# A change to a kernel

A Trainium2 kernel in raw Bass. Each change is traced through the code before it is run; then its result is given, and at the end why.

## The inputs

From the reference program:

~~~python
D_MODEL = 1024
BATCH = 1
SEQ = 256
DEPTH = 2
GRID_W = 64
CTX_LEN = 256
HEAD_DIM = 64
N_HEADS_A = 8
N_KV_A = 2
N_HEADS_B = 8
N_HEADS_C = 8
N_KV_C = 2
MIX_WIDTH = HEAD_DIM * (N_HEADS_A + N_HEADS_B + N_HEADS_C)
Q_BLOCK = 128
NB_ROWS = 8
NB_COLS = 16
WINDOW = 128
ROPE_THETA = 10000.0
EPS = 1e-6
IN_SIZES = (
    N_HEADS_A * HEAD_DIM, N_KV_A * HEAD_DIM, N_KV_A * HEAD_DIM,
    N_HEADS_B * HEAD_DIM, N_HEADS_B * HEAD_DIM, N_HEADS_B * HEAD_DIM,
    N_HEADS_C * HEAD_DIM, N_KV_C * HEAD_DIM, N_KV_C * HEAD_DIM,
    MIX_WIDTH,
)
IN_WIDTH = sum(IN_SIZES)
NSA_HEADS = 8
NSA_KV_GROUPS = 2
NSA_REP = NSA_HEADS // NSA_KV_GROUPS
CMP_LEN = 32
CMP_STRIDE = 16
CMP_HIDDEN = 128
SEL_BLOCK = 64
SEL_TOPK = 16
WINDOW_2 = 512
MOBA_HEADS = 8
MOBA_BLOCK = 256
MOBA_TOPK = 3
D_FF = 2816
NEG = -1e30
TINY = 1e-30
FORCE_BONUS = 1e4
NSA_WIDTH = NSA_HEADS * HEAD_DIM
NSA_KV_WIDTH = NSA_KV_GROUPS * HEAD_DIM
MOBA_WIDTH = MOBA_HEADS * HEAD_DIM
def setup_inputs(seed=0):
    out = dict(first_inputs(seed))
    for name, value in second_inputs(seed + 1).items():
        if name != "x":
            out[name + "_2"] = value
    return out
def setup_inputs(seed=0):
    import zlib
    import numpy as np
    out = dict(_drawn_inputs(seed))
    spreads = {}
    factors = {'q_norm_a': 8.0,
     'k_norm_a': 8.0,
     'rpb_b': 8.0,
     'sink_c': 8.0,
     'ffn1_norm_2': 8.0,
     'mix_norm_2': 8.0,
     'cmpk_pos_2': 8.0,
     'cmpv_pos_2': 12.953,
     'ffn2_norm_2': 8.0,
     'final_norm_2': 31.999}
    for name, (base, spread) in spreads.items():
        noise = np.random.default_rng([zlib.crc32(name.encode()), seed]).standard_normal(out[name].shape)
        drawn = base * np.exp(spread * noise) if base else spread * noise
        out[name] = __import__('jax').numpy.asarray(drawn.astype(out[name].dtype))
    for name, factor in factors.items():
        out[name] = (out[name] * factor).astype(out[name].dtype)
    return out
~~~

## The kernel

This version passes the check below. Parts that the changes do not touch are left out, as marked.

~~~python
from contextlib import ExitStack
from dataclasses import asdict, dataclass
import numpy as np
import concourse.bass as bass
from concourse import mybir
F32 = mybir.dt.float32
F32R = mybir.dt.float32r
ACT = mybir.ActivationFunctionType
ALU = mybir.AluOpType
AX = mybir.AxisListType
P = 128
D = 1024
KT = D // P
T = 256
TT = T // P
HD = 64
# ... lines 17 to 19 left out
GRID_W = 64
NB_ROWS, NB_COLS = 8, 16
# ... lines 22 to 70 left out
        of = [token_tiles(m, j, ctx) for j in pairs_of(m)]
# ... lines 72 to 104 left out
    one = {}
    at = dict.fromkeys(COUNTED, 0)
# ... lines 107 to 114 left out
    two = {}
    start = dict(at)
    for s in block2_stages():
        s.at = dict(at)
        two[s.name] = s
# ... lines 120 to 125 left out
def tick_tables():
    of_panel, of_step = {}, {}
    for s in [*ONE.values(), *TWO.values()]:
        p, q, t = s.at["panels"], s.at["steps"], s.at["ticks"]
        if s.name.startswith("down"):
# ... lines 131 to 136 left out
            continue
# ... lines 138 to 161 left out
def turn_slots(m, nq):
    if m == "B":
        slots = [[], [], [], []]
    elif m == "C":
        slots = [[("q", 2), ("q", 3)], [("k", 0), ("k", 1)], [("q", 0), ("q", 1)], []]
        slots = slots if nq == 4 else [slots[2], slots[1], [], []]
    elif nq == 4:
# ... lines 169 to 186 left out
for _name, _n in (("ones", P), ("sel", 2), ("eps", 1), ("ident", P),
# ... lines 188 to 206 left out
def program(nc, ctx, xin, smallg, small1, small2, consts, rpb, weights, out):
    def sb(name, cols, dt=F32):
        return ctx.enter_context(nc.sbuf_tensor(name, [P, cols], dt))
    def sem(name):
        return ctx.enter_context(nc.semaphore(name))
# ... lines 212 to 246 left out
    psum = ctx.enter_context(nc.psum_tensor("bank", [P, 8 * 512], F32))
    banks = [psum[:, i * 512:(i + 1) * 512] for i in range(8)]
    def const(name, rows=slice(0, P)):
        a, b = CONST[name]
        return cst[rows, a:b]
    ident, ones, eps = const("ident"), const("ones"), const("eps")
# ... lines 253 to 282 left out
    scores, negmax, exped, normed = sem("scores"), sem("negmax"), sem("exped"), sem("probs_normed")
    probT, probT_out, pv = sem("probs_turned"), sem("probs_turned_out"), sem("values_added")
    omul, uhi, usplit = sem("heads_gated"), sem("u_hi_ready"), sem("u_split_ready")
# ... lines 286 to 293 left out
    gates_in, compress_in = sem("branch_gate_weights_in"), [sem(f"compression_weights_in{j}") for j in range(2)]
    last_latents, xl_ready, xc_ready = sem("last_latents_projected"), sem("latents_scaled"), sem("ctx_scaled")
    inv_cols, scale_rows, inva_ready = sem("token_inverses"), sem("token_inverses_over_rows"), sem("latent_inverses_copied")
    pool_tile, q_roped = sem("latents_normed_by_gpsimd"), sem("queries_roped")
    folded, fold_out = sem("column_groups_added"), sem("added_groups_read")
    gate_last, gate_tanh, gate_last_out = sem("gate_last_quarter"), sem("gate_last_tanh"), sem("gate_last_quarter_out")
    x_weighted = sem("residual_weighted")
# ... lines 301 to 306 stand in the diff
        loaded[0]: (0, 16), loaded[1]: (0, 16), gates_in: (16, 0), compress_in[0]: (16, 0), compress_in[1]: (48, 0),
        hi_ready: (2 * (L["panels"] - len(PLAIN)), 4), lo_ready: (2 * (L["panels"] - len(PLAIN)), 4),
        folded: (3, 0), fold_out: (3, 0),
        tick: (L["ticks"], 2), tile_done: (L["tiles"], 0), freed: (L["steps"], 2),
        sqa_ready: (4 * L["norms"], 0), acca_ready: (L["norms"], 0), std_ready: (L["norms"], 0), suma_done: (L["norms"], 0), pool_chain: (2 * (L["norms"] - 1), 0),
        rs_ready: (3, 0), rcol_turned: (1, 0), rcol_ready: (1, 0),
        table_in: (FT, 1), hid_gated: (2 * FT, 2), xhi_ready: (8 * L["norms"], 0), x_split: (8 * L["norms"], 0),
        small2_in: (1, 0), turned: (L["turns"], 0), turn_out: (L["turns"], 0), turn_hi: (L["turns"] - 2, 0),
        scores: (L["units"], 0), negmax: (L["units"], 0), exped: (L["units"], 0), normed: (L["units"], 0),
        probT: (L["groups"], 0), probT_out: (L["groups"], 0), pv: (L["groups"], 0),
        omul: (L["pairs"], 0), uhi: (L["pairs"], 0), usplit: (L["pairs"], 0), roped: (4, 0),
# ... lines 318 to 325 left out
    def now(s, n):
        if Place.layer is not None:
            n = n + Place.layer * grows[s][0]
        if Place.turn is not None and grows[s][1]:
            n = n + Place.turn * grows[s][1]
        return n
    class Chain:
        def __init__(self, s):
            self.s, self.n = s, 0
        def next(self):
            self.n += 1
            return now(self.s, self.n)
# ... lines 338 to 387 left out
    def step_main(s):
        return psum[:, 1024 * (s % 2):1024 * (s % 2) + 1024].rearrange("p (c t) -> p c t", c=2)[:, :, 0:T]
    def step_rest(s):
        return psum[:, 1024 * (s % 2):1024 * (s % 2) + 1024].rearrange("p (c t) -> p c t", c=2)[:, :, T:2 * T]
# ... lines 392 to 409 left out
    class Step:
# ... lines 411 to 413 left out
        pair: int
        first: bool
        last: bool
        deferred: list
# ... lines 418 to 426 left out
        one = bias[:, a:a + T]
# ... lines 428 to 431 left out
        one = bias[:, BIASES:BIASES + P]
# ... lines 433 to 436 left out
        steps, pairs = [], []
# ... lines 438 to 525 left out
        _, _, heads, tiles = head_part(j, wctx)
# ... lines 527 to 531 left out
    def mask_at(c):
        return [(c, P, HD, 256), (c + HD, HD, 2 * HD, 384)]
    def stat(u, field, n):
        a = (u % 8) * 8 + field
        return stats[:, a:a + n]
    def stat2(g, field, n):
        one = stat(2 * g, field, 1)
        return bass.AP(one.tensor, one.offset, [list(one.ap[0]), [8, 2], [1, n]])
# ... lines 540 to 546 stand in the diff
    def turn_bank(b):
        return banks[4 + b % 3]
    def probs(u):
        return work[:, (u % 4) * 512:(u % 4) * 512 + 512]
    def probsT(g):
        return tok[:, PT0 + (g % 2) * 1024:PT0 + (g % 2) * 1024 + 1024]
    def by_head(ap, c, n):
        return ap.rearrange("p (e q) -> p e q", e=2)[:, :, c:c + n]
# ... lines 555 to 574 left out
    def gate_of(blk, pair):
        i, c = pair
        return gates[:, i * 512 + c * T:i * 512 + c * T + T]
    def u_of(part, blk, pair):
        i, c = pair
# ... lines 580 to 584 left out
    def _(sp):
# ... lines 586 to 608 left out
        for layer in range(LAYERS):
            Place.layer = layer
            first = layer * L["panels"]
            for i, n in enumerate(RAWS):
# ... lines 613 to 616 left out
                sp.dma_start(raw_of(m, 0, PAN), weights[first + m]).then_inc(landed(m)[0], 16)
                if m == cmp0:
                    sp.dma_start(gates[:, 1792:1792 + KT * 32], weights[first + NSA_G][:, 0:KT * 32]).then_inc(gates_in, 16)
                    sp.dma_start(tok[:, 3584:3584 + PAN], weights[first + kv0 + 1]).then_inc(compress_in[0], 16)
                if n == TWO["nsa_q"].at["panels"]:
                    for q0, q1 in ((0, 8), (8, 12), (12, 16)):
                        to = compress_weights(1, q0)
                        to = bass.AP(to.tensor, to.offset, [list(to.ap[0]), [1, (q1 - q0) * P]])
                        sp.dma_start(to, weights[first + kv0 + 3][:, q0 * P:q1 * P]).then_inc(compress_in[1], 16)
# ... lines 626 to 631 left out
    def _(pool):
# ... lines 633 to 640 left out
        chain = Chain(pool_chain)
# ... lines 642 to 689 left out
    def _(act):
        chain = Chain(act_chain)
        Place.layer = Place.turn = None
        def round_half(n, h):
# ... lines 694 to 701 left out
            act.activation(slot_hi(n, a, b), raw_of(n, a, b), ACT.Copy).then_inc(hi_ready, 1)
# ... lines 703 to 716 left out
        def modulate_first(k, n):
            st = ONE["ada", 0]
            def rows(j):
                begin(st.at["steps"] + j)
                r = ROWS0 + (j % 2) * PW
                act.activation(tok[:, r:r + PW], banks[5 + j % 2][:, 0:PW], ACT.Copy).then_inc(freed, 1)
            for t in range(KT // 2):
                rows(2 * t)
                rows(2 * t + 1)
                if t < 2:
                    round_half(n, t)
                for kt in (2 * t, 2 * t + 1):
                    for part, normed in ((0, lat_normed), (1, ctx_normed)):
                        act.wait_ge(normed, kt + 1)
# ... lines 731 to 734 left out
        def second_norm():
# ... lines 736 to 747 left out
            act.activation(inva, banks[5][:, 0:T], ACT.Copy).then_inc(inva_ready, 1)
# ... lines 749 to 764 left out
            act.activation(invb, banks[5][:, 0:T], ACT.Copy).then_inc(invb_ready, 1)
# ... lines 766 to 779 left out
        def attention(blk, mixer, with_ctx, st):
            steps, pairs = attention_plan(blk, mixer, with_ctx)
            g0, p0 = st.at["groups"], st.at["pairs"]
            late = late_gate(mixer, st.layer) if blk == 1 else 0
            sooner = 2 if blk == 1 and mixer == "A" and with_ctx else 0
            for i in range(len(steps) + 6):
                if late and i == 2:
                    act.wait_ge(gate_last, late)
                    w = 2 * T if with_ctx else T
                    act.activation(gates[:, 1536:1536 + w], late_bank(mixer, st.layer)[:, 0:w], ACT.Tanh, scale=0.5).then_inc(gate_tanh, 1)
                for r, slot in enumerate(ADA_SLOTS[mixer] if st.panels and blk == 1 else ()):
                    n, row = st.at["panels"] + r, ADA_ROW[mixer] + r
                    if i == slot + 1:
                        if row:
                            act.wait_ge(row_turned, row)
                        act.wait_ge(tick, PANEL_TICK[n])
                        act.activation(cmpw[:, 0:PW], banks[7][:, 0:PW], ACT.Copy).then_inc(row_out, 1)
                j = i - 2
                if 0 <= j < len(steps):
                    g = g0 + j
                    act.wait_ge(probT, now(probT, g + 1))
# ... lines 801 to 807 stand in the diff
                for r, slot in enumerate(ADA_SLOTS[mixer] if st.panels and blk == 1 else ()):
                    if 0 <= i + sooner - slot - 4 < 2:
                        round_half(st.at["panels"] + r + 2, i + sooner - slot - 4)
                if i < len(steps):
                    g = g0 + i
                    for e, un in enumerate(steps[i].units):
                        u = 2 * g + e
                        act.wait_ge(negmax, now(negmax, u + 1))
                        if e == 0 and g >= 2:
                            act.wait_ge(probT, now(probT, g - 1))
                        for k, (c, w, sink, _) in enumerate(un.segs):
# ... lines 819 to 821 left out
                            x = act.activation(probs(u)[:, c:c + w], score_bank(u, st)[:, c:c + w], ACT.Exp, bias=stat(u, k, 1),
# ... lines 823 to 828 left out
                if 0 <= j < len(steps) and steps[j].last:
                    pr = steps[j].pair
                    act.wait_ge(omul, now(omul, p0 + pr + 1))
                    act.activation(u_of(ahi, blk, pairs[pr]), gated(p0 + pr), ACT.Copy).then_inc(uhi, 1)
        def turns(b, top, bottom):
            act.wait_ge(turned, now(turned, b + 1))
            act.activation(*top, ACT.Copy)
            act.activation(*bottom, ACT.Copy).then_inc(turn_out, 1)
        def turns_hi(b, dst, scale=1.0):
            act.wait_ge(turned, now(turned, b + 1))
            act.activation(dst, tile4(turn_bank(b)[:, :], dst.shape[1]), ACT.Copy, scale=scale).then_inc(turn_hi, 1)
# ... lines 840 to 843 left out
        for l in range(LAYERS):
# ... lines 845 to 857 left out
            for m in MIX1:
                def qkv(m):
                    st = ONE["qkv" + m, l]
                    s, tiles = st.at["steps"] - 1, st.at["tiles"]
                    for j in range(st.panels):
                        n = st.at["panels"] + j
                        if j in pairs_of(m):
                            round_panel(n + 2)
                            continue
                        s += 1
                        if j - 1 in pairs_of(m):
# ... lines 869 to 871 left out
                            if m == "B" and j < 4:
                                (hi, _), per, w, scale = near_tiles(j - 1, wctx)
                                for tt in range(last + 1):
                                    act.wait_ge(*((tile_done, tiles + tt + 1) if tt < last else (tick, PANEL_TICK[n])))
                                    act.activation(hi[:, tt * per:(tt + 1) * per, 0:w], tile4(step_banks(s)[tt % 2][:, :], per), ACT.Copy,
# ... lines 877 to 881 left out
                                continue
                            for tt in range(last + 1):
                                act.wait_ge(*((tile_done, tiles + tt + 1) if tt < last else (tick, PANEL_TICK[n])))
                                e = act.activation(tok[:, sec + tt * 512:sec + (tt + 1) * 512], step_banks(s)[tt % 2][:, :], ACT.Copy)
# ... lines 886 to 890 left out
                            continue
                        late = m == "A" and j == 2
# ... lines 893 to 899 left out
                        for c in range(2 if full else 1):
                            bk = step_banks(s)[c][:, :].rearrange("p (t w) -> p t w", t=2)
                            for a, w, (sec, col) in [(x[2], x[3], (x[0], x[1])) for x in kinds]:
                                dst = tok[:, sec:sec + 2048].rearrange("p (t w) -> p t w", t=4)[:, 2 * c:2 * c + 2, col:col + w]
                                e = act.activation(dst, bk[:, :, a:a + w], ACT.Copy)
# ... lines 905 to 914 left out
                        if late:
# ... lines 916 to 922 left out
                        if late and wctx:
# ... lines 924 to 946 left out
                def wout(m):
                    st = ONE["wout" + m, l]
                    for q in range(4):
                        if m == "C" and wctx:
# ... lines 951 to 957 left out
                            if q == 2:
                                continue
# ... lines 960 to 963 left out
                        elif q % 2:
# ... lines 965 to 1003 left out
        for layer in range(LAYERS):
# ... lines 1005 to 1008 left out
            def up(st, first_hidden):
                s0, n0 = st.at["steps"], st.at["panels"]
                with act.Fori(0, FT // 2) as turn:
# ... lines 1012 to 1014 left out
                    for j in range(2):
# ... lines 1016 to 1019 left out
                        act.activation(tile4(up_rest(j), 2), step_rest(s), ACT.Copy).then_inc(rest_out, 1)
# ... lines 1021 to 1026 left out
                        act.activation(dst, gu[:, T:2 * T], ACT.Copy).then_inc(hhi_ready, 1)
                    Place.turn = None
            def residual_rest(s, factor):
# ... lines 1030 to 1032 left out
                act.activation(tile4(work[:, 2048:2560], 2), step_rest(s), ACT.Copy, scale=factor).then_inc(rest2_out, 1)
            def down(st, next_weight):
# ... lines 1035 to 1037 left out
                for n in range(DOWN_PANELS):
                    if not last or n + 2 < DOWN_PANELS:
                        round_half(st.at["panels"] + n + 2, 0)
                    for j, e in enumerate(DOWN_STEP_ENDS):
                        if (e - 1) // NB == n:
                            if j < RESTS:
                                residual_rest(st.at["steps"] + j, 0.5)
                            if last:
                                continue
# ... lines 1047 to 1056 left out
            q0, kv0, m0 = (TWO[x].at["panels"] for x in ("nsa_q", "nsa_kv", "moba_qkv"))
            round_panel(q0)
            begin(s)
            act.wait_ge(rcol_turned, now(rcol_turned, 1))
            act.activation(rcol[:, :], banks[7][:, T:T + 4:2], ACT.Copy).then_inc(rcol_ready, 1)
# ... lines 1062 to 1068 left out
            act.activation(gate_rows, step_banks(s)[0], ACT.Copy).then_inc(freed, 1)
            round_panel(q0 + 1)
            def tokens(name, c):
# ... lines 1072 to 1077 left out
                for tt in range(TT):
                    act.wait_ge(*((tick, now(tick, PANEL_TICK[n])) if tt else (tile_done, now(tile_done, st.at["tiles"] + c + 1))))
# ... lines 1080 to 1082 left out
                    elif name == "nsa_kv":
# ... lines 1084 to 1090 left out
            def compress_out(j):
                s = TWO["nsa_kv"].at["steps"] + 2 * j + 1
                begin(s)
                act.activation(compress_rows(j), step_banks(s)[0][:, 0:P], ACT.Copy).then_inc(freed, 1)
# ... lines 1095 to 1127 left out
            act.activation(kct[0:32, 0:HD], banks[7][0:32, 0:HD], ACT.Copy).then_inc(cm_act, 1)
# ... lines 1129 to 1139 left out
            act.activation(cmp_keys_part(0, 0), cmp_keys_from(0), ACT.Copy)
            act.activation(cmp_keys_part(0, 1), cmp_keys_from(1), ACT.Copy).then_inc(cm_act, 1)
# ... lines 1142 to 1152 left out
            act.activation(pcT, banks[7][:, 0:T], ACT.Copy).then_inc(cm_act, 1)
# ... lines 1154 to 1158 left out
            for j in range(4):
# ... lines 1160 to 1165 left out
                act.activation(ahi[:, H2 + 2048 + j * 512:H2 + 2048 + (j + 1) * 512],
                               work[:, (j % 2) * 1024 + 512:(j % 2) * 1024 + 1024], ACT.Copy).then_inc(mhi_ready, 1)
# ... lines 1168 to 1187 left out
    def _(dve):
        chain = Chain(dve_chain)
# ... lines 1190 to 1207 left out
        def weighted_rope_tables():
            a = NSMALL1 + SMALL1["qn"][0]
            for to, name, first in zip(rope_q, ("cos1", "sin1", "nsin1"), (0, 0, HALF)):
                to, table = tile4(to, TT), tile4(const(name), TT)
                w = to.shape[2]
                o = dve.tensor_tensor(to, table, bcast(sm1[:, a + first:a + first + w], 1, TT), ALU.mult)
            o.then_inc(dve_chain, 1)
            dve.wait_ge(dve_chain, chain.next())
        def second_norm(k):
            st = ONE["wout" + MIX1[-1], 0]
            n = st.at["panels"] + 3
            def normed(kt):
# ... lines 1220 to 1236 left out
            normed(0)
            normed(1)
            latents_lo(0)
            normed(2)
            latents_lo(1)
            normed(4)
# ... lines 1243 to 1246 left out
            normed(6)
# ... lines 1248 to 1277 left out
        def modulate_first(k, n):
# ... lines 1279 to 1291 left out
            for t in range(KT // 2):
                pair_modulation(t)
                for kt in (2 * t, 2 * t + 1):
                    for part, normed in ((0, lat_normed), (1, ctx_normed)):
                        a = kt * 2 + part
                        dve.scalar_tensor_tensor(x_first(kt)[:, part * T:(part + 1) * T], x_of(kt, part * T, (part + 1) * T),
                                                 moda[:, a:a + 1], inv[part], ALU.mult, ALU.mult).then_inc(normed, 1)
# ... lines 1299 to 1338 left out
        def attention(blk, mixer, with_ctx, st):
            steps, pairs = attention_plan(blk, mixer, with_ctx)
            g0, p0 = st.at["groups"], st.at["pairs"]
            late = late_gate(mixer, st.layer) if blk == 1 else 0
# ... lines 1343 to 1348 left out
            for i in range(len(steps) + 6):
# ... lines 1350 to 1356 left out
                if far_tail and j == len(steps) - 2:
                    y = gated(p0 + steps[j].pair)
                    dve.wait_ge(last_inverse, 1)
                    dve.wait_ge(usplit, p0 + steps[j].pair - 1)
                    dve.wait_ge(gate_last_out, late)
                    dve.scalar_tensor_tensor(y, out_bank[:, T:2 * T], 0.5, gate_of(1, pairs[-1]), ALU.mult,
                                             ALU.mult).then_inc(last_weighed, 1)
                if far_tail and j == len(steps) - 1:
                    dve.wait_ge(pv, now(pv, g0 + j + 1))
                    dve.wait_ge(last_weighed, 1)
                    dve.tensor_tensor(y, out_bank[:, 0:T], y, ALU.mult).then_inc(omul, 1)
                elif 0 <= j < len(steps) and steps[j].last:
                    pr = steps[j].pair
                    dve.wait_ge(pv, now(pv, g0 + j + 1))
                    if p0 + pr - 1 >= 1:
                        dve.wait_ge(usplit, now(usplit, p0 + pr - 1))
                    y = gated(p0 + pr)
                    if late and pairs[pr][0] == NPAIR - 1:
                        dve.wait_ge(gate_last_out, late)
                        m = dve.scalar_tensor_tensor(y, out_bank[:, 0:T], 0.5, gate_of(1, pairs[pr]), ALU.mult, ALU.mult)
                    elif blk == 1:
                        m = dve.tensor_tensor(y, out_bank[:, 0:T], gate_of(1, pairs[pr]), ALU.mult)
                    else:
                        m = dve.tensor_copy(y, out_bank[:, 0:T])
                    if steps[j].deferred:
                        m.then_inc(dve_chain, 1)
                        dve.wait_ge(dve_chain, chain.next())
                        m = dve.tensor_tensor(y, out_bank[:, T:2 * T], y, ALU.mult)
                    m.then_inc(omul, 1)
# ... lines 1386 to 1391 left out
                if 0 <= j < len(steps) and not steps[j].deferred:
                    for e, un in enumerate(steps[j].units):
                        u = 2 * (g0 + j) + e
# ... lines 1395 to 1402 left out
                        for k, (c, w, _, _) in enumerate(un.segs):
                            m = dve.tensor_scalar(probs(u)[:, c:c + w], probs(u)[:, c:c + w], inv[:, k:k + 1], None, ALU.mult)
                        m.then_inc(normed, 1)
# ... lines 1406 to 1413 left out
                for e in range(2 if i < len(steps) else 0):
                    un, u = steps[i].units[e], 2 * (g0 + i) + e
                    dve.wait_ge(scores, now(scores, u + 1))
                    bank = score_bank(u, st)
                    if un.bias is not None:
# ... lines 1419 to 1423 left out
                        continue
                    ns = len(un.segs)
                    nm = stat(u, 0, ns)
                    if un.added is not None:
# ... lines 1428 to 1430 left out
                        continue
# ... lines 1432 to 1448 left out
                if late and i == 2:
                    dve.wait_ge(gate_tanh, late)
                    w = 2 * T if with_ctx else T
                    g = gates[:, 1536:1536 + w]
                    dve.scalar_tensor_tensor(g, g, 1.0, late_bank(mixer, st.layer)[:, 0:w], ALU.add, ALU.mult).then_inc(gate_last_out, 1)
                j = i - 1
                if 0 <= j < len(steps) and steps[j].deferred:
                    g, un = g0 + j, steps[j].units[0]
# ... lines 1457 to 1463 left out
                    for k in range(ns):
                        o = dve.tensor_copy(by_head(inverse_rows(blk, g, k), 0, HD), bcast(stat2(g, 4 + k, 1)[:, :, 0], 2, HD))
                    o.then_inc(normed, 2)
                j = i - 5
                if 0 <= j < len(steps) and steps[j].last:
                    pr = steps[j].pair
                    dve.wait_ge(uhi, now(uhi, p0 + pr + 1))
                    dve.tensor_tensor(u_of(alo, blk, pairs[pr]), gated(p0 + pr), u_of(ahi, blk, pairs[pr]).bitcast(F32),
# ... lines 1472 to 1514 left out
        def rope(src, dst, heads, cos, sin, nsin, rows=P, dup=False):
            x = src.rearrange("p (h e f) -> p h e f", h=heads, e=2)
            t1 = work[0:rows, 0:heads * HD].rearrange("p (h e f) -> p h e f", h=heads, e=2)
            t2 = work[0:rows, 512:512 + heads * HD].rearrange("p (h e f) -> p h e f", h=heads, e=2)
# ... lines 1519 to 1523 left out
            a, b = work[0:rows, 0:heads * HD], work[0:rows, 512:512 + heads * HD]
# ... lines 1525 to 1535 left out
        for l in range(LAYERS):
# ... lines 1537 to 1602 left out
            def rotate(j):
                if j == 2:
                    rope_tiles(K1, 0, 2, dup=True)
                elif j is not None:
                    rope_tiles(Q1, j * PW, 4, **({} if wctx else {"tables": rope_q}))
                for tt in range(4 if j == 2 else 2 if j is None else 0):
                    tabs = [const(x)[:, tt * w:tt * w + HALF] for x, w in (("cos1", HD), ("sin1", HALF), ("nsin1", HALF))] if tt < 2 else None
                    if j is None:
                        q = tok[:, Q1 + tt * 512:Q1 + (tt + 1) * 512]
                        rope(q, q, 8, *tabs)
                        continue
# ... lines 1614 to 1621 left out
            def qkv(m):
                st = ONE["qkv" + m, l]
                for j in range(st.panels):
                    n = st.at["panels"] + j + 2
                    late = m == "A" and j == 2
                    if m == "B" and j in (1, 3):
                        near_lo(j - 1)
                    if not late:
# ... lines 1630 to 1632 left out
                    if m == "A":
                        dve.wait_ge(freed, st.at["steps"] + j + 1)
                        head_norm(j, n if late else None)
# ... lines 1636 to 1663 left out
            def wout(m):
# ... lines 1665 to 1671 left out
                for q in range(4):
                    s = st.at["steps"] + q
                    if m == "C" and wctx:
                        if q >= 2:
                            dve.wait_ge(last_latents, q - 1)
                            residual_c(q, 0).then_inc(lat_done, 1)
                            continue
# ... lines 1679 to 1683 left out
                        continue
# ... lines 1685 to 1726 left out
        for layer in range(LAYERS):
# ... lines 1728 to 1795 left out
            def rotate(tt, what):
# ... lines 1797 to 1800 left out
                elif what == "nsa_k":
# ... lines 1802 to 1807 left out
            q0, kv0, m0 = (TWO[x].at["panels"] for x in ("nsa_q", "nsa_kv", "moba_qkv"))
            sq0, skv0, s0 = (TWO[x].at["steps"] for x in ("nsa_q", "nsa_kv", "moba_qkv"))
            split_panel(q0)
# ... lines 1811 to 1817 left out
            split_panel(q0 + 1)
# ... lines 1819 to 1839 left out
            rope(kct[0:32, 0:HD], kct[0:32, P:2 * P], 1, *[const(x)[0:32] for x in ("cosc", "sinc", "nsinc")], rows=32, dup=True)
# ... lines 1841 to 1881 left out
            g0 = tile4(gT[:, :], 2).rearrange("p q (h b) -> p q h b", b=3)[:, :, :, 0]
            dve.tensor_tensor(tile4(cstat[:, 0:16], 2), tile4(cstat[:, 0:16], 2), g0, ALU.mult).then_inc(dve_chain, 1)
# ... lines 1884 to 1929 left out
            Place.layer = None
        dve.wait_ge(x_weighted, 3)
        dve.wait_ge(scale_rows, 4)
        for j in range(3):
            dve.tensor_tensor(x_pair(j), x_pair(j), bcast(banks[5][:, 0:T], 1, 2), ALU.mult).then_inc(x_done, 1)
        for kt in (KT - 2, KT - 1):
            m = dve.scalar_tensor_tensor(x_of(kt), x_of(kt), smg[:, 8 + kt:9 + kt], banks[5][:, 0:T], ALU.mult, ALU.mult)
        m.then_inc(x_done, 1)
# ... lines 1938 to 1943 stand in the diff
            return pe.matmul(dst, wlo_, xhi_, start=False, stop=stop, skip_group_check=True)
        def mm2(bank, whi_, wlo_, xhi_, start, stop):
            pe.matmul(bank.rearrange("p (c t) -> p c t", c=2), whi_, with_rest(xhi_), start=start, stop=False, skip_group_check=True)
            return pe.matmul(bank[:, 0:T], wlo_, xhi_, start=False, stop=stop, skip_group_check=True)
        def need(n, half):
            pe.wait_ge(lo_ready, now(lo_ready, 2 * split_index(n) + half + 1))
        def take(s):
            if s - 1 >= 1:
# ... lines 1952 to 1970 left out
        def feature_major_rest(n, bank, m, rhs, inputs=None, blocks=range(NB)):
# ... lines 1972 to 1978 left out
        def token_major(n, dst, blk, tt, width=PW, inputs=None, tiles=range(KT), fresh=True):
# ... lines 1980 to 2005 left out
        def token_half(n, half, banks_of, blk, s, done=(), near=None):
            for quarter in range(2):
                for tt, bank in enumerate(banks_of):
                    if half + quarter == 0 and tt in done:
                        continue
# ... lines 2011 to 2028 left out
        def warming(n, bank=banks[5], source=work[:, 2048:2560]):
            for _ in range(n):
                pe.matmul(bank[:, 0:T], ones, source[:, 0:T], start=True, stop=True, skip_group_check=True)
        def to_columns(rows, dst):
            for e in range(2):
                o = pe.matmul(dst[:, 2 * e:2 * e + 2], rows[:, e * P:(e + 1) * P], const("sel"),
# ... lines 2035 to 2043 left out
        def token_sums(bank, squares, ready, steps, done=None):
# ... lines 2045 to 2052 left out
        def over_rows_of_tokens(bank, part):
            pe.wait_ge(inv_cols, part + 1)
            for tt in range(TT):
                one = cstat[:, 4 * part + 2 * tt:4 * part + 2 * tt + 1]
                col = bass.AP(one.tensor, one.offset, [list(one.ap[0]), [0, P]])
                o = pe.transpose(bank[:, tt * P:(tt + 1) * P], col, ident)
# ... lines 2059 to 2072 left out
        def turn(b, blocks):
            if b - 2 >= 1:
                pe.wait_ge(turn_out, now(turn_out, b - 2))
            for k, src in enumerate(blocks):
                o = pe.transpose(turn_bank(b)[:, k * P:(k + 1) * P], src, ident)
            o.then_inc(turned, 1)
        def attention(blk, mixer, with_ctx, st, ahead):
            steps, pairs = attention_plan(blk, mixer, with_ctx)
# ... lines 2081 to 2086 stand in the diff
                    if i < 2:
                        pe.wait_ge(freed, now(freed, st.at["steps"] - 1 + i))
                    if g >= 2:
                        pe.wait_ge(exped, now(exped, 2 * g - 2))
                    if blk == 1 and i == 4 and late_part(mixer, st.layer):
                        turned_all = ONE["turn" + mixer, st.layer]
                        pe.wait_ge(turn_out, turned_all.at["turns"] + turned_all.turns)
# ... lines 2094 to 2103 left out
                    for k, (c, n, pick, rows) in enumerate(masks):
                        for e in range(2):
                            o = pe.matmul(score_bank(2 * g + e, st)[:, c:c + n], rounded(e, pick, P), rounded(e, rows, n),
# ... lines 2107 to 2109 left out
                if late and i == 1:
# ... lines 2111 to 2113 left out
                    pe.wait_ge(turn_out, now(turn_out, TWO["turn_moba"].at["turns"] + 2 * TT))
                if 0 <= j < len(steps):
                    g = g0 + j
                    if g >= 1:
                        pe.wait_ge(probT_out, now(probT_out, g))
                    for e, un in enumerate(steps[j].units):
                        if steps[j].deferred:
# ... lines 2121 to 2129 stand in the diff
                for r, slot in enumerate(ADA_SLOTS[mixer] if st.panels and blk == 1 else ()):
                    row = ADA_ROW[mixer] + r
                    if i == slot + 2:
                        pe.wait_ge(row_out, row + 1)
                        c = MOD_COLS + 4 * row
                        to_columns(cmpw[:, 0:PW], banks[7][:, c:c + 4]).then_inc(row_turned, 1)
                j = i - 3
                if blk == 2 and i == len(steps) + 2:
# ... lines 2138 to 2153 stand in the diff
                        pe.matmul(out_bank[:, 0:T], vblk[:, pr * P:(pr + 1) * P], pcT, start=True, stop=False,
                                  skip_group_check=True)
                    for k, (e, v, c, n, q0, start) in enumerate(step.adds):
                        o = pe.matmul(out_bank[e * HD:(e + 1) * HD, q0:q0 + n], v, probsT(g)[:, c:c + n],
                                      start=start, stop=k >= len(step.adds) - 2, skip_group_check=True)
                    o.then_inc(pv, 1)
                if far_tail and j == len(steps) - 2:
                    g = g0 + len(steps) - 1
                    pe.wait_ge(normed, 2 * g + 2)
                    pe.transpose(out_bank[:, T + P:2 * T], inverse_rows(blk, g, 0), ident).then_inc(last_inverse, 1)
# ... lines 2164 to 2185 left out
        for l in range(LAYERS):
# ... lines 2187 to 2223 left out
            def qkv(m):
                st = ONE["qkv" + m, l]
                s = st.at["steps"] - 1
                for j in range(st.panels):
                    n = st.at["panels"] + j
                    if j in pairs_of(m):
                        tiles = token_tiles(m, j, wctx)
                        pair = [step_banks(s + 1 + tt // 2)[tt % 2] for tt in range(tiles)]
                        near = near_tiles(j, wctx)[1:3] if m == "B" and j < 4 else None
                        token_half(n, 0, pair, 1, s + 1, done=(0, 1) if j == 0 else (), near=near)
                        token_half(n + 1, 1, pair, 1, s + 1, near=near)
                        s += tiles // 2
                        continue
                    if j - 1 in pairs_of(m):
                        continue
                    s += 1
                    if m == "A" and j == 0 and wctx:
                        continue
# ... lines 2242 to 2263 left out
            def qkv_ahead(m, k):
# ... lines 2265 to 2267 left out
                for tt in tiles:
                    if tt == 0:
                        take(s)
                    if m == "B":
                        feature_quarter(st.at["panels"], 0, 0, step_banks(s)[tt], tt, *near_tiles(0, wctx)[1:3])
                        continue
# ... lines 2274 to 2280 left out
            def gate(m):
# ... lines 2282 to 2284 left out
                for j in range(2):
                    n, s = st.at["panels"] + j, st.at["steps"] + j
                    take(s)
                    for c in range(1 if j and late_gate(m, l) and not late_part(m, l) else 2):
                        split = j == 1 and (wctx or m == "A" and c == 1)
                        to = late_bank(m, l) if c and late_part(m, l) and j else step_banks(s)[c]
                        o = feature_major(n, to[:, 0:w], c,
# ... lines 2292 to 2298 left out
                        if slots[2 * j + c] and b == ONE["turn" + m, l].at["turns"]:
# ... lines 2300 to 2302 left out
                            if ONE["attn" + m, l].at["pairs"] >= 1:
                                pe.wait_ge(omul, now(omul, ONE["attn" + m, l].at["pairs"]))
# ... lines 2305 to 2309 left out
                        if split and late_part(m, l):
                            feature_major(n, to[:, 0:w], c,
                                          lambda b: (act_x(ahi, 1, b, 0, w), act_x(alo, 1, b, 0, w)),
                                          range(4, 6), begins=False, ends=False)
                        elif split:
                            feature_major(n, to[:, 0:w], c,
# ... lines 2316 to 2324 left out
            def wout_tile(kt, halves, done=()):
                st, at = ONE["woutC", l], ONE["attnC", l]
                for c in halves:
                    if c in done:
                        continue
# ... lines 2330 to 2369 left out
            def wout(m):
# ... lines 2371 to 2377 left out
                for j in range(2):
                    n = st.at["panels"] + j
                    for c in range(2):
                        if m == "C" and j == 0:
                            continue
                        s = st.at["steps"] + 2 * j + c
                        take(s)
                        if m == "C" and wctx and j == 1:
                            if c == 0:
                                wout_last_tiles(n)
                            continue
# ... lines 2389 to 2412 left out
        for layer in range(LAYERS):
# ... lines 2414 to 2417 left out
            def up_turn(st, k, sums):
                for j in range(2):
                    n, s = st.at["panels"] + j, st.at["steps"] + j
                    take(s)
                    late = sums is norm_both
                    turn = 4 if late else 6
                    for blocks in (range(0, turn), range(turn, NB)) if j == 0 else (range(NB),):
                        for c in range(2):
                            o = feature_major_rest(n, step_banks(s)[c], c, lambda b: act_x(ahi, 2, b, 0, T),
                                                   inputs=(x_split, 8 * k, 1) if j == 0 and c == 0 else None, blocks=blocks)
                            if sums is not None and j == 0 and (c, blocks[0]) == ((1, turn) if late else (0 if sums is norm_last else 1, 0)):
# ... lines 2429 to 2460 left out
            def tok_panels(name, width=PW, which=None):
                st = TWO[name]
                for j in range(st.panels) if which is None else (which,):
                    n, s = st.at["panels"] + j, st.at["steps"] + j
                    take(s)
                    first = name == "cmp_kv"
                    for tiles in (range(0, 6), range(6, KT)) if first else (range(KT),):
                        for tt in range(TT):
                            o = token_major(n, step_banks(s)[0][:, tt * PW:tt * PW + width], 2, tt, width,
                                            8 * TWO["norm2"].at["norms"] if first and tt == 0 else None, tiles, not first or tt == 0)
                            if first and tt + tiles[0] == 0:
# ... lines 2472 to 2475 left out
            for tt in range(TT):
                o = pe.matmul(banks[7][:, T + 2 * tt:T + 2 * tt + 2], rs[:, tt * P:(tt + 1) * P], ident[:, 0:2],
# ... lines 2478 to 2543 left out
            pe.transpose(banks[7][:, 0:P], kct[:, P:2 * P], ident).then_inc(cm_pe, 1)
# ... lines 2545 to 2567 left out
            for qt in range(TT):
                o = pe.transpose(banks[7][:, qt * P:(qt + 1) * P], cmpw[:, qt * P:(qt + 1) * P], ident)
# ... lines 2570 to 2616 left out
def columns(w, c0, width=PW):
    k = w.shape[0] // P
    return w[:, c0:c0 + width].reshape(k, P, width).transpose(1, 0, 2).reshape(P, k * width)
def weight_stream(a):
# ... lines 2621 to 2629 left out
    def pair(w, c0):
# ... lines 2631 to 2633 left out
    at = {"A": (0, hb, 0), "B": (768, 1280, 1), "C": (2304, 2816, 2)}
    for l in range(LAYERS):
        w_in, w_out = a["w_in"][l], a["w_out"][l]
        gate0 = w_in.shape[1] - 3 * hb
        def qkv(m):
            for j in range(QKV_PANELS[m]):
                if j in pairs_of(m):
                    for x in pair(w_in, at[m][0] + j * PW):
                        put(x)
                elif j - 1 not in pairs_of(m):
# ... lines 2644 to 2650 left out
        def ada(layer, first, count):
            for j in range(first, first + count):
# ... lines 2653 to 2671 left out
    for l in range(LAYERS):
# ... lines 2673 to 2687 left out
        for x in pair(w_in, 0):
            put(x)
        for x, part in zip(("cmpk_w1_2", "cmpv_w1_2"), pair(w_in, kv0 + PW)):
# ... lines 2691 to 2693 left out
        for j in range(3):
            for x in pair(w_in, moba0 + j * 2 * PW):
# ... lines 2696 to 2709 left out
def constants():
    c = np.zeros((P, NCONST), np.float32)
    def put(name, v, rows=P):
        a, b = CONST[name]
        c[0:rows, a:b] = v
    i, j = np.arange(P)[:, None], np.arange(P)[None, :]
    put("ident", np.eye(P))
# ... lines 2717 to 2751 left out
def bias_tiles(rpb):
    t = np.arange(T)
    row, col = t // GRID_W, t % GRID_W
    dr = row[None, :] - row[:, None] + NB_ROWS - 1
    dc = np.clip(col[None, :] - col[:, None] + NB_COLS - 1, 0, 2 * NB_COLS - 2)
    tiles = rpb.reshape(LAYERS * NH, 2 * NB_ROWS - 1, 2 * NB_COLS - 1)[:, dr, dc]
    first = np.clip(col - NB_COLS // 2, 0, GRID_W - NB_COLS)
    tiles = np.where((col[None, :] >= first[:, None]) & (col[None, :] < first[:, None] + NB_COLS), tiles, NEG)
    tiles = tiles.reshape(LAYERS * NPAIR, 2, TT, P, T).transpose(0, 2, 3, 1, 4)
    return tiles.reshape(LAYERS * NPAIR * TT, P, 2 * T)
def small_tiles(a):
    s1 = np.zeros((P, LAYERS, NSMALL1), np.float32)
    s2 = np.zeros((P, LAYERS, NSMALL2), np.float32)
    for l in range(LAYERS):
        for name, v in (("norm_w", by_feature(a["norm_w"][l])), ("ada_b", by_feature(a["ada_b"][l])),
                        ("qn", a["q_norm_a"][l][None]), ("kn", a["k_norm_a"][l][None]), ("sink", a["sink_c"][l][None])):
            s1[:, l, slice(*SMALL1[name])] = v
        for name, v in (("n1", by_feature(a["ffn1_norm_2"][l])), ("n2", by_feature(a["mix_norm_2"][l])),
                        ("n3", by_feature(a["ffn2_norm_2"][l])), ("w2k", a["cmpk_w2_2"][l]), ("w2v", a["cmpv_w2_2"][l])):
            s2[:, l, slice(*SMALL2[name])] = v
        s2[:, l, slice(*SMALL2["n1_next"])] = by_feature(a["ffn1_norm_2"][min(l + 1, LAYERS - 1)])
        for k, x in enumerate(("cmpk_pos_2", "cmpv_pos_2")):
            p0 = SMALL2["pos"][0] + 16 * k
            s2[:, l, p0:p0 + 16] = a[x][l].reshape(16, P).T
# ... lines 2776 to 2783 left out
    both = np.concatenate([a["x"][0].T.reshape(KT, P, T), a["ctx"][0].T.reshape(KT, P, T)], 2)
# ... lines 2785 to 2795 left out
~~~

## The check

Each version is built for the chip and then run in the instruction-level simulator with its race detector on. The run must end, and the outputs must be finite and agree with the reference within bounds. A version can fail by a data race, a semaphore race, a deadlock, NaN or inf, wrong values, a read of memory that it has not written, or a refusal by the build. The simulator fills memory that was never written with NaN and refuses most reads of bytes that still belong to an earlier tile.

## Change 1, to the kernel above

~~~diff
--- before.py
+++ after.py
@@ -301,6 +301,7 @@
     x_done = sem("residual_done")
     last_inverse, last_weighed = sem("far_last_inverses_turned"), sem("far_last_gate_weighed")
     dve_chain, act_chain = sem("dve_chain"), sem("act_chain")
+    half_spread = sem("inverses_of_upper_queries_turned")
     stored = sem("stored")
     L = PER_LAYER
     grows = {
@@ -540,7 +541,14 @@
     def inverse_rows(blk, g, k):
         a = (K1, M2 + 1536)[blk - 1] + (g % 4) * 2 * P + k * P
         return tok[:, a:a + P]
-    prob_banks = psum[:, 4 * 512:6 * 512]
+    def prob_half(h, c):
+        return banks[4 + h][:, c // 2:c // 2 + HD]
+    def turned_from(c, n):
+        x = psum[:, 4 * 512:6 * 512].rearrange("p (h e x) -> p h e x", h=2, e=2)[:, :, :, c // 2:(c + n) // 2]
+        return x.rearrange("p h e (b q) -> p h e b q", q=HD)
+    def turned_to(g, c, n):
+        x = probsT(g).rearrange("p (e x) -> p e x", e=2)[:, :, c:c + n]
+        return x.rearrange("p e (b h q) -> p h e b q", h=2, q=HD)
     out_bank = banks[6]
     def late_bank(m, l):
         return banks[7 if late_part(m, l) else 6]
@@ -801,7 +809,13 @@
                     if g >= 2:
                         act.wait_ge(pv, now(pv, g - 1))
                     for c, n in steps[j].copies:
-                        o = act.activation(by_head(probsT(g), c, n), by_head(prob_banks, c, n), ACT.Copy)
+                        to, turned_in = turned_to(g, c, n), turned_from(c, n)
+                        if n == 512:
+                            o = act.activation(to.rearrange("p h e b q -> p h (e b) q"),
+                                               turned_in.rearrange("p h e b q -> p h (e b) q"), ACT.Copy)
+                            continue
+                        for b in range(n // P):
+                            o = act.activation(to[:, :, :, b, :], turned_in[:, :, :, b, :], ACT.Copy)
                     o.then_inc(probT_out, 1)
                 if blk == 1 and 3 <= i + sooner < 5:
                     round_half(ONE["gate" + mixer, st.layer].at["panels"] + 3, i + sooner - 3)
@@ -1938,6 +1952,7 @@
     @block.tensor
     def _(pe):
         Place.layer = Place.turn = None
+        halves = Chain(half_spread)
         def mm3(dst, whi_, wlo_, xhi_, xlo_, start, stop):
             pe.matmul(dst, whi_, xhi_, start=start, stop=False, skip_group_check=True)
             pe.matmul(dst, whi_, xlo_, start=False, stop=False, skip_group_check=True)
@@ -2081,6 +2096,25 @@
             g0, p0 = st.at["groups"], st.at["pairs"]
             late = late_gate(mixer, st.layer) if blk == 1 else 0
             far_tail = blk == 1 and mixer == "C" and not with_ctx
+            def turn_probs(g, e, c, d, h):
+                rows = slice(h * HD, (h + 1) * HD)
+                return pe.transpose(prob_half(h, e * 512 + d), probs(2 * g + e)[rows, c:c + P], ident[rows, h * HD:(h + 1) * HD])
+            def out_bank_free(j):
+                if late and j == 0:
+                    pe.wait_ge(gate_last_out, late)
+                if steps[j].first and p0 + steps[j].pair >= 1:
+                    pe.wait_ge(omul, now(omul, p0 + steps[j].pair))
+                if steps[j].deferred:
+                    pe.wait_ge(normed, now(normed, 2 * (g0 + j) + 2))
+            def spread(j, h):
+                rows = slice(h * HD, (h + 1) * HD)
+                for k, q0 in steps[j].deferred:
+                    a = T + q0 + h * HD
+                    o = pe.transpose(out_bank[:, a:a + HD], inverse_rows(blk, g0 + j, k)[rows], ident[rows, h * HD:(h + 1) * HD])
+                return o
+            def whole_spread(j, k):
+                q0 = T + steps[j].deferred[k][1]
+                pe.transpose(out_bank[:, q0:q0 + P], inverse_rows(blk, g0 + j, k), ident)
             for i in range(len(steps) + 3):
                 if i < len(steps):
                     g = g0 + i
@@ -2121,9 +2155,17 @@
                             pe.wait_ge(exped, now(exped, 2 * g + e + 1))
                         else:
                             pe.wait_ge(normed, now(normed, 2 * g + e + 1))
+                        if e and i >= 3 and steps[i - 3].deferred:
+                            out_bank_free(i - 3)
+                            spread(i - 3, 0).then_inc(half_spread, 1)
                         for c, d in un.blocks:
-                            o = pe.transpose(prob_banks[:, e * 512 + d:e * 512 + d + P], probs(2 * g + e)[:, c:c + P], ident)
+                            turn_probs(g, e, c, d, 0)
+                            o = turn_probs(g, e, c, d, 1)
                     o.then_inc(probT, 1)
+                    if i >= 3 and steps[i - 3].deferred:
+                        halves.n += 1
+                        pe.wait_ge(half_spread, halves.n)
+                        spread(i - 3, 1)
                 for r, slot in enumerate(GATE_SLOTS if blk == 2 else ()):
                     if i == slot and i < len(steps) + 2:
                         branch_gate(st, r)
@@ -2138,16 +2180,12 @@
                     ahead(2)
                 if 0 <= j < len(steps):
                     g, step = g0 + j, steps[j]
-                    if late and j == 0:
-                        pe.wait_ge(gate_last_out, late)
-                    if step.first and p0 + step.pair >= 1:
-                        pe.wait_ge(omul, now(omul, p0 + step.pair))
                     if far_tail and j == len(steps) - 1:
                         pe.wait_ge(last_weighed, 1)
-                    elif step.deferred:
-                        pe.wait_ge(normed, now(normed, 2 * g + 2))
-                        for k, q0 in step.deferred:
-                            pe.transpose(out_bank[:, T + q0:T + q0 + P], inverse_rows(blk, g, k), ident)
+                    elif not (step.deferred and i < len(steps) + 2):
+                        out_bank_free(j)
+                        for k in range(len(step.deferred)):
+                            whole_spread(j, k)
                     pe.wait_ge(probT_out, now(probT_out, g + 1))
                     if step.cmp:
                         pr = pairs[step.pair][0]
~~~

### Trace

1. Hunks in order.
   - (a) New semaphore `half_spread`.
   - (b) `prob_banks` goes. `prob_half` and `turned_from` describe banks 4 and 5 split by query half instead of by head, and `turned_to` is the matching view of `probsT(g)`.
   - (c) ACT's copy from banks 4/5 to `probsT(g)` takes the new layout.
   - (d) `halves = Chain(half_spread)` on PE.
   - (e) Helpers `turn_probs`, `out_bank_free`, `spread`, `whole_spread`.
   - (f) PE turns 64-row halves, and issues the halves of the deferred inverses (bank 6) around the second unit's transposes.
   - (g) The old waits and whole spread stay for the remaining cases.

2. Layout written by PE. `prob_half(h, e * 512 + d)` starts at column `(e*512+d)//2` of bank 4+h.
   - e=0, d=0 gives columns 0..63. e=0, d=384 gives 192..255. e=1, d=0 gives 256..319. e=1, d=384 gives 448..511.
   - All stay inside one 2 KiB bank, and blocks at multiples of 128 do not overlap.

3. Layout read by ACT. `turned_from` splits 1024 columns into h stride 512, e stride 256, b stride 64, q stride 1.
   - Element (h,e,b,q) is therefore bank 4+h, column e*256+64b+q, which is what PE wrote for d=128b.
   - `turned_to` has h stride 64, e stride 512, b stride 128, q stride 1, so it lands at e*512+128b+64h+q. That is the old destination of query row 64h+q.
   - Example: h=1, e=1, d=128, q=5 goes from bank 5 column 325 to destination 512+128+64+5=709. The old copy put query 69 of that block at 640+69=709. Values agree.

4. Operand ranks. For n=512, (e b) merges on both sides: source 256=4*64, destination 512=4*128. That leaves three free dims. For smaller n each b gives [p,h,e,q], also three free dims. For n=256, `range(2)` covers both blocks. The read is fp32 from PSUM and the write goes to SBUF, both legal for ScalarE.

5. Operand legality of the halves. `probs(...)[rows, c:c+P]` is [64,128], and `ident[rows, h*64:(h+1)*64]` is a true 64x64 identity starting on the same partition, 0 or 64. The output is [128,64]. The Trainium skill's TensorE page allows row tiles starting at 0/32/64/96. The identity comes from `put("ident", np.eye(P))`, so the diagonal block at rows and columns 64..127 is itself an identity.

6. Do two row tiles meet in one bank? The Trainium skill's PSUM page says TensorE writes from different row tiles must not hit one bank at once, and that the chip does not arbitrate.
   - Per block, h=0 goes to bank 4 and h=1 to bank 5. In every block and both units, bank 4 sees only rows 0..63 and bank 5 only rows 64..127.
   - Splitting by h rather than e is exactly what keeps them apart.

7. Bank 6 receives both halves. `spread(i - 3, 0).then_inc(half_spread, 1)` is row tile 0, and `spread(i - 3, 1)` is row tile 64.
   - Between them stands `pe.wait_ge(half_spread, halves.n)`, and the increment sits on the last transpose of the first half, so all of half 0 has landed.
   - After half 1 come value matmuls whose moving operand `probsT(g)[:, ...]` has all 128 rows. They need the row groups half 1 uses, and they precede the next step's half 0. No separate-tile pair is left unordered.

8. Semaphore count. The increment fires for `e and i >= 3 and steps[i-3].deferred`. `halves.n` grows under the same test, in the same block, once per step.
   - First such step: increment to 1, wait 1. Second: 2 and 2.
   - `now()` is not used, so `grows[half_spread]` is never looked up. The layer loops are Python `range`, hence unrolled, and the single `halves` object counts globally. A raw total is therefore right in layer 1 as well. Only PE increments and waits.

9. Are all deferred spreads issued exactly once? The value part has j=i-3 with i up to len+2. The transpose part pairs with ACT's `j = i - 2`; PE's own assignment is in left-out lines, but `i < len(steps) + 2` fits it.
   - Steps 0..len-2 are spread at i=3..len+1. Step len-1 at i=len+2 goes through `whole_spread`.
   - With far_tail the last step takes only `last_weighed`. Its omul wait falls away if it was `first`. DVE forms y at j=len-2 and multiplies that same y at len-1, so both steps belong to one pair and the last is not first. That closes it.

10. Does the earlier wait deadlock? At iteration i, PE now waits in `out_bank_free(i-3)` before raising probT for step i-2.
   - `normed` for step i-3 comes from DVE's `j = i - 1` part in its iteration i-2, which needs exped of step i-3. ACT raises that in its iteration i-3, whose copies need probT of step i-5 and `pv` of step i-7.
   - `omul` of the preceding pair needs pv of step i-4, which PE issued in iteration i-1. Even if DVE reaches it in iteration i after negmax(i), the scores of step i are issued at the top of PE's iteration i.
   - `gate_last_out` for j=0 at i=3 needs ACT's tanh at i=2, before its copies of step 0. None needs probT(i-2).

11. Bank 6 readers. DVE reads `out_bank[:, 0:T]` and `[:, T:2 * T]` before omul. Half 0 is issued only after `out_bank_free`, which carries the omul wait for a first step. A non-first step whose spread is split has no pending read in its pair. Half 1 follows on the same queue. The spreads still lie between values(j-1) and values(j), so whatever bits their transposes clear are cleared at the same point of the accumulation.

12. Bank 5 is now written during e=0, formerly only at e=1. ACT's previous copy is closed by `pe.wait_ge(probT_out, now(probT_out, g))`, ahead of both units. For a first step of an attention, the e=0 exped/normed wait follows earlier in-order ACT and DVE work.

13. Buffer reuse. `o` at `o.then_inc(probT, 1)` is the last h=1 transpose, since `spread` has its own `o`. The TensorE page says matmuls complete in program order, so probT covers the h=0 half too. `probs(u)` is rewritten only after that probT.

14. `branch_gate` now runs after the spread at i<len+2. Its body is left out. It formerly ran before the omul wait, so the printed order gives no sign that it touches bank 6.

15. Weighing: no printed line breaks. The riskiest new access is the second half of the inverses entering bank 6 from another row tile, closed by `pe.wait_ge(half_spread, halves.n)`. The split of banks 4/5 by h closes the other. The forecast is a pass, with remaining doubt on left-out lines.

Verdict before the run: it passes the check (chance of passing: 77 in 100).

### Result

The version failed with a data race.

~~~text
PsumBankConflict: PSUM bank conflict (core 0): PE WRITE(bank) and the earlier PE WRITE(bank) both use PSUM bank 6, partitions 0-31, and nothing orders them: the earlier instruction is PE instruction #570 and engine PE is only synchronized with PE instructions through #569. PSUM collision: two Tensor Engine matmuls from different row tiles (stationary operands at SBUF partitions 64 and 0, tiling mode 64x128) write the same PSUM bank quadrant (partitions 0-127 and 0-127) without ordering. The PE array runs different row tiles of one tiling mode concurrently; on trn2 this is NRT error 1004 (PSUM_COLLISION) at 4 or more fp32 columns per matmul and silently wrong sums at 1-2 columns.
Prior Instruction I-7473 :  PE Matmult wait:S[inverses_of_upper_queries_turned]>=1 out=[dt.float32@bank_set+3392:[[4096, 128], [1, 64]]] in=[dt.float32@consts_sb_set+58243:[[907, 64], [1, 64]], dt.float32@token_major_set+395264:[[6144, 64], [1, 128]]] start_tensor_calc=True stop_tensor_calc=True is_transpose=True tile_size=(64, 128) tile_position=(64, 0) 
Current Instruction I-7502 :  PE Matmult wait:S[probs_normed]>=4 out=[dt.float32@bank_set+3456:[[4096, 128], [1, 64]]] in=[dt.float32@consts_sb_set+131:[[907, 64], [1, 64]], dt.float32@token_major_set+2304:[[6144, 64], [1, 128]]] start_tensor_calc=True stop_tensor_calc=True is_transpose=True tile_size=(64, 128) tile_position=(0, 0)  update:S[inverses_of_upper_queries_turned]++1
~~~

## Trying a fix

The message names two PE writes to bank 6, which starts at column 3072. The earlier, I-7473, carries `half_spread` >= 1 and starts at 3392 = 3072 + T + 64: the upper half (rows 64) of step 0's inverses. The current one, I-7502, carries `probs_normed` >= 4, so g = 1, and starts at 3456 = 3072 + T + 128: the next step's lower half (rows 0). PE has waited only through #569, while the upper half is #570: `spread(i - 3, 1)` raises nothing. The value matmuls that step 7 counts on lie between them in queue order only. A repair can be a completion increment on each upper half and a wait for it before the next lower half. `half_spread` can count both. Banks 4 and 5 keep one row tile each, so `turn_probs` needs no such wait.

~~~diff
--- before.py
+++ after.py
@@ -2158,4 +2158,6 @@
                         if e and i >= 3 and steps[i - 3].deferred:
                             out_bank_free(i - 3)
+                            if halves.n:
+                                pe.wait_ge(half_spread, halves.n)
                             spread(i - 3, 0).then_inc(half_spread, 1)
                         for c, d in un.blocks:
@@ -2164,7 +2166,7 @@
                     o.then_inc(probT, 1)
                     if i >= 3 and steps[i - 3].deferred:
-                        halves.n += 1
-                        pe.wait_ge(half_spread, halves.n)
-                        spread(i - 3, 1)
+                        halves.n += 2
+                        pe.wait_ge(half_spread, halves.n - 1)
+                        spread(i - 3, 1).then_inc(half_spread, 1)
                 for r, slot in enumerate(GATE_SLOTS if blk == 2 else ()):
                     if i == slot and i < len(steps) + 2:
~~~

Each split step now counts two: the lower half waits for the even total before it, the upper half for the odd total, and every increment follows the wait before it. Both row-tile changes in bank 6 are thereby ordered, across attentions and layers too. PE waits only for its own earlier instructions, so no new cycle arises. The doubt is a later fault, in the whole spreads or the left-out score banks, that the early stop hid. A pass is likelier. Chance of passing: 80 in 100.

The patched version passed the check.

The pass confirms that the missing order between an upper half and the next lower half was what stopped the check, and that no second fault that the check reports remained. How the array treats the queued value matmuls stays open; the patched version was not run on a chip. The patch cures the fault with completion waits and keeps the whole change. PE can no longer issue a lower half before the previous upper half completes. An increment on the upper half itself is not the only possible source for the wait: `pv` is raised by each step's last value matmul, which is issued after the upper half and completes after it, so a wait for the previous step's `pv` would order the pair too. That form was not run.

## Why change 1 failed

The deciding rule, that different row tiles of one tiling mode may not write one PSUM bank and quadrant unordered, is in the Trainium skill's PSUM page and in the message.

Before the change each deferred inverse was turned by one transpose over all 128 rows, so bank 6 received no pair of separate row tiles from the spreads and queue order on PE was enough.

On a chip, 128-row value matmuls stand between the pair in the queue. The run does not settle whether they keep the tiles apart, so harm is unclear; not run.

The trace in hindsight. Step 7 went wrong: "No separate-tile pair is left unordered." It reached the right pair, half 1 against the next step's half 0, and closed it by assuming that the 128-row value matmuls between them separate the row tiles. That was issue order plus an assumption about the array's row groups.

The printed code showed the gap. `out_bank_free` waits only for `gate_last_out`, `omul` and `normed`, none of which needs half 1 of the previous step when both steps belong to one pair. Step 8 counted one increment per step and found the count consistent, without asking what that increment left uncovered.

Step 11 holds for what it treats: its "Half 1 follows on the same queue" concerns the DVE reads of bank 6, which the waits in `out_bank_free` also keep ahead of half 1. Step 15 repeated the fault of step 7: "no printed line breaks" rested on `pe.wait_ge(half_spread, halves.n)`, which orders only half 0 before half 1. Step 6 stated the rule correctly, and its separation of banks 4 and 5 stands unchanged in the patched version, which passed.

To carry over. When transposes are split into row tiles of one tiling mode that write the same bank and quadrant of PSUM, check that a completion wait, direct or through another engine, or an explicit drain orders them in both directions round the loop: first half to second, and second half to the next step's first. Full-height matmuls in between on the PE queue did not count as an order for the checker.
